# A change to a kernel

A Trainium2 kernel in Tile. Each change is traced through the code before it is run; then its result is given, and at the end why.

## The inputs

From the reference program:

~~~python
D_MODEL = 1024
BATCH = 1
SEQ = 512
DEPTH = 2
HEAD_DIM = 64
A_GROUPS = 4
A_WIDTH = A_GROUPS * HEAD_DIM
A_CHUNK = 128
B_HEADS = 4
B_WIDTH = B_HEADS * HEAD_DIM
RET_CHUNK = 128
ROPE_BASE = 10000.0
C_HEADS = 8
C_KV_HEADS = 2
C_WIDTH = C_HEADS * HEAD_DIM
C_KV_WIDTH = C_KV_HEADS * HEAD_DIM
CMP_BLOCK = 32
CMP_STRIDE = 16
SEL_BLOCK = 64
N_SEL = 8
WINDOW = 512
Q_BLOCK = 128
D_MIX = A_WIDTH + B_WIDTH + C_WIDTH
IN_COLS = 2 * A_WIDTH + 4 * B_WIDTH + C_WIDTH + 6 * C_KV_WIDTH + 3 * C_HEADS
D_FF = 2816
CONV_WIDTH = 3
DN_ALPHA = (2 * DEPTH) ** 0.25
DN_BETA = (8 * DEPTH) ** -0.25
LN_EPS = 1e-5
NEG = -1e30
BIG = 1e30
kernel_name = 'hymba_style_gmlp_retnet_nsa_deepnorm_block'
_first_inputs = setup_inputs
_narrow_inputs = setup_inputs
~~~

The reference program's inputs, by name, type and shape:

~~~text
x: float32 [1, 512, 1024]
c: float32 [1, 1024]
w_ada: float32 [2, 1024, 6144]
b_ada: float32 [2, 6144]
w_in: float32 [2, 1024, 2840]
a_ln_g: float32 [2, 4, 64]
a_ln_b: float32 [2, 4, 64]
a_ws: float32 [2, 4, 128, 128]
a_bs: float32 [2, 4, 128]
b_gn_g: float32 [2, 4, 64]
b_gn_b: float32 [2, 4, 64]
c_pos_k: float32 [2, 32, 64]
c_w1_k: float32 [2, 2048, 64]
c_w2_k: float32 [2, 64, 64]
c_pos_v: float32 [2, 32, 64]
c_w1_v: float32 [2, 2048, 64]
c_w2_v: float32 [2, 64, 64]
w_out: float32 [2, 1024, 1024]
ln1_g: float32 [2, 1024]
ln1_b: float32 [2, 1024]
w_up: float32 [2, 1024, 5632]
conv_w: float32 [2, 3, 5632]
conv_b: float32 [2, 5632]
w_down: float32 [2, 2816, 1024]
ln2_g: float32 [2, 1024]
ln2_b: float32 [2, 1024]
~~~

## The kernel

This version passes the check below. Parts that the changes do not touch are left out, as marked.

~~~python
import math
from contextlib import ExitStack
import numpy as np
import concourse.bass as bass
import concourse.tile as tile
from concourse import mybir
from concourse._compat import with_exitstack
F32 = mybir.dt.float32
F32R = mybir.dt.float32r
BF16 = mybir.dt.bfloat16
AF = mybir.ActivationFunctionType
OP = mybir.AluOpType
AX = mybir.AxisListType
P = 128
S = 512
D = 1024
NT = S // P
KD = D // P
L = 2
HD = 64
IN_COLS = 2840
DFF = 2816
NFF = DFF // P
EPS = 1e-5
ALPHA = (2 * L) ** 0.25
NEG = -1e30
NCMP = 31
PB = 5
C_ZA, C_QB, C_KB, C_VB, C_GB = 0, 512, 768, 1024, 1280
C_QC, C_KCM, C_VCM, C_KSL, C_VSL, C_KWN, C_VWN = 1536, 2048, 2176, 2304, 2432, 2560, 2688
_TABS = [("ident", P), ("cs", NT * 64), ("zx", 8), ("cdec", 2),
         ("m01", 32), ("gmask", P), ("vm", 2), ("cmask", P), ("mcmp", S)]
TAB = {}
# ... lines 34 to 37 left out
NTAB = _o
UNDO = [float(np.exp(-P * np.log1p(-np.exp2(-5.0 - h)))) for h in range(4)]
KTAB = TAB["cmask"][0]
def _tables():
    t = np.zeros((P, NTAB), np.float32)
    def put(name, a):
        a0, a1 = TAB[name]
        t[:, a0:a1] = np.asarray(a, np.float32).reshape(P, a1 - a0)
# ... lines 46 to 70 left out
class Weights:
    AHEAD = 2
    on_pool = ("rq", "rk", "rv", "rg", "wo")
    def __init__(self, nc, pool, jobs):
        self.nc, self.pool, self.jobs = nc, pool, jobs
        self.i = 0
        self.raw = {}
        self.parts = {}
        self.slots = {}
    def load(self, i):
        if i >= len(self.jobs) or i in self.raw or i in self.parts:
            return
        t = self.pool.tile([P, 1024], F32, tag="wraw", name="wraw", bufs=3)
        for view, src in self.jobs[i][2]:
            self.nc.sync.dma_start(view(t), src)
        self.raw[i] = t
    def split(self, i):
        if i >= len(self.jobs) or i in self.parts:
            return
        key, n, srcs = self.jobs[i]
        self.load(i)
        t = self.raw.pop(i)
        if n == "raw":
# ... lines 94 to 97 left out
        else:
            hi = self.pool.tile([P, 1024], F32R, tag="whi", name="whi", bufs=3)
            lo = self.pool.tile([P, 1024], F32R, tag="wlo", name="wlo", bufs=3)
# ... lines 101 to 109 left out
    def next(self, key, ahead=AHEAD, loads=3):
# ... lines 111 to 117 left out
        for j in range(i + 1, i + 1 + ahead):
            if j < len(self.jobs) and self.jobs[j][1] != "raw":
                for j2 in range(i + 1, j):
                    self.load(j2)
                self.split(j)
        for j in range(i + 1, i + 1 + loads - raw):
            self.load(j)
        return r
@with_exitstack
def tile_trunk(ctx, tc, I, tab, out, dbg=None, layers=L):
    nc = tc.nc
    V, A, G, T = nc.vector, nc.scalar, nc.gpsimd, nc.tensor
    const = ctx.enter_context(tc.tile_pool(name="const", bufs=1))
    wpool = ctx.enter_context(tc.tile_pool(name="w", bufs=2))
    pool = ctx.enter_context(tc.tile_pool(name="sb", bufs=1))
    psum = ctx.enter_context(tc.tile_pool(name="ps", bufs=8, space=bass.MemoryType.PSUM))
    def ps():
        return psum.tile([P, 512], F32, tag="ps", name="ps")
    def t2(dt=F32):
        return pool.tile([P, 512], dt, tag="t2", name="t2", bufs=4)
    def m4(name):
        return pool.tile([P, 1024], F32, tag="m4", name=name, bufs=5)
    def big(name, dt=F32):
        return pool.tile([P, 13 * P], dt, tag="big", name=name, bufs=4)
    def pt(dt=F32):
        return pool.tile([P, 512], dt, tag="p", name="pt", bufs=PB)
    def hA(name, dt=F32R):
        return pool.tile([P, 4, 512], dt, tag="hA", name=name, bufs=4)
    def hB(name, dt=F32R):
        return pool.tile([P, 4, 512], dt, tag="hB", name=name, bufs=4)
    def h4(name, dt=F32R):
        return pool.tile([P, 2, 512], dt, tag="h4", name=name, bufs=1)
    def load(dst, src):
        tc.keep_in_program_order(nc.sync.dma_start(dst, src))
    def show(name, ap):
        if dbg is not None and name in dbg:
            nc.sync.dma_start(dbg[name], ap)
    def mark(name):
        if dbg is not None and "_mark" in dbg:
            dbg["_mark"](nc, name)
    def sub(o, a, hi):
        V.tensor_tensor(o, a, hi.bitcast(F32), op=OP.subtract)
    jobs = []
    def in_src(l, c0, w):
        return I["w_in"][l].rearrange("(k p) n -> p k n", p=P)[:, :, c0:c0 + w]
    def job_cols(key, l, parts, k0=0, k1=KD):
        tot = sum(w for _, w in parts)
        kk = k1 - k0
        srcs = []
        off = 0
        for c0, w in parts:
            srcs.append((lambda t, off=off, w=w, tot=tot, kk=kk:
                         t[:, :kk * tot].rearrange("p (k n) -> p k n", k=kk)[:, :, off:off + w],
                         in_src(l, c0, w)[:, k0:k1, :]))
            off += w
        jobs.append((key, kk * tot, srcs))
    ADA_RUNS = {0: (0, D), 1: (3 * D, 4 * D), 2: (2 * D, 5 * D)}
    WO_EARLY = 1
    WO_ORDER = ([(cc, h) for h in range(2) for cc in range(WO_EARLY)] +
                [(cc, h) for cc in range(WO_EARLY, 4) for h in range(2)])
    ADA_AT = [n for n in range(4, 60) if n % 8 != 7]
    def ada_jobs(l, bank):
        wa = I["w_ada"][l].rearrange("(p k) n -> p k n", k=KD)
        return [(("ada", l, bank, k, h), "raw", [(lambda t: t[:, :D], wa[:, k, c0:c0 + D])])
                for k in range(KD) for h, c0 in enumerate(ADA_RUNS[bank])] + [None, None]
    def job_tm(key, l, parts):
        for h in range(2):
            job_cols(key + (h,), l, parts, 4 * h, 4 * h + 4)
    def job_rows(key, ap, r0, ncol, c0, nr):
        srcs = [(lambda t: t[:, :nr * ncol].rearrange("p (k n) -> p k n", k=nr),
                 ap[r0:r0 + nr * P, c0:c0 + ncol].rearrange("(k p) n -> p k n", p=P))]
        jobs.append((key, nr * ncol, srcs))
    VGK = ((0, 3), (3, 6), (6, 8))
# ... lines 191 to 226 left out
    cin = const.tile([P, KD], F32, name="cin")
    nc.sync.dma_start(cin, I["c"].rearrange("b (p k) -> p (b k)", k=KD))
    ce = const.tile([P, KD], F32, name="ce")
    A.activation(ce, cin, AF.Exp, scale=-1.0)
    V.tensor_scalar(ce, ce, 1.0, None, op0=OP.add)
    V.reciprocal(ce, ce)
    V.tensor_tensor(ce, ce, cin, op=OP.mult)
    tb = const.tile([P, KTAB], F32, name="tb")
    def tabv(name):
        a, b = TAB[name]
        return tb[:, a:b]
# ... lines 238 to 240 left out
    identb = const.tile([P, P], BF16, name="identb")
    cmaskb = const.tile([P, P], BF16, name="cmaskb")
    mcmpb = const.tile([P, S], BF16, name="mcmpb")
    mhalf = const.tile([P, 16], F32, name="mhalf")
    def tables():
        load(tb[:, P:], tab[:, P:KTAB])
        tm_, tm2 = t2()[:, :P], t2()
        load(tm_, tab[:, KTAB:KTAB + P])
        load(tm2, tab[:, KTAB + P:])
        G.tensor_copy(identb, ident)
        G.tensor_copy(cmaskb, tm_)
        G.tensor_copy(mcmpb, tm2)
        G.memset(mhalf, -0.5)
    ones = const.tile([P, 32], F32, name="ones")
    V.memset(ones, 1.0)
    ones_row = const.tile([1, P], F32, name="ones_row")
    V.memset(ones_row, 1.0)
    XA = const.tile([P, NT, D], F32, name="xa")
    X = [XA[:, t, :] for t in range(NT)]
    def bcast_row(dst, src):
        load(dst, src[None, :].to_broadcast([P, src.shape[0]]))
    def ada_bank(l, bank):
        pm = ps()
        bt = ada_bias(l, bank)
        for k in range(KD):
            for h in range(2):
                raw = ws.next(("ada", l, bank, k, h))
                for a2 in range(2):
                    a = 2 * h + a2
                    T.matmul(pm[32 * a:32 * a + 32, :], ce[:, k:k + 1].to_broadcast([P, 32]), raw[:, a2 * 512:(a2 + 1) * 512],
                             start=(k == 0), stop=(k == KD - 1), tile_position=(0, 32 * a))
                yield
        yield from ada_finish(l, bank, pm, bt)
    def ada_dve(l, bank):
# ... lines 275 to 288 left out
        for a in range(4):
            T.matmul(pm[32 * a:32 * a + 32, :], ones, accs[a // 2][:, (a % 2) * 512:(a % 2 + 1) * 512],
                     start=True, stop=True, tile_position=(0, 32 * a))
        yield
        yield from ada_finish(l, bank, pm, bt)
    def ada_bias(l, bank):
        bt = pool.tile([P, 512], F32, tag="adab", name="adab", bufs=1)
        for a in range(4):
            c0 = ADA_RUNS[bank][a // 2] + 512 * (a % 2)
            nc.gpsimd.dma_start(bt[32 * a:32 * a + 32, :], I["b_ada"][l][None, c0:c0 + 512].to_broadcast([32, 512]))
        return bt
    def ada_finish(l, bank, pm, bt):
        ms = pool.tile([P, 512], F32, tag="modg", name="modg", bufs=1) if bank == 2 else bt
        V.tensor_tensor(ms, pm, bt, op=OP.add)
        res = ms
        yield
        if bank != 2:
            pc = ps()
            for j in range(4):
                T.transpose(pc[:, j * P:(j + 1) * P], ms[:, j * P:(j + 1) * P], ident)
            res = pool.tile([P, 2, KD], F32, tag="modc", name="modc", bufs=3)
            V.tensor_copy(res.rearrange("p s (a j) -> p (s a) j", j=4),
                          pc.rearrange("p (j s x) -> p s j x", j=4, s=4)[:, :, :, 0])
            V.tensor_scalar(res[:, 1, :], res[:, 1, :], 1.0, None, op0=OP.add)
        ada_out[l, bank] = res
        yield
    ada_out = {}
    IN_HALVES = 4
    START_AT = 2
    SCALE_POOL = 0
    R_ENG = V
    FILL_RATE = 1.0
    N_ENG, N_ENG2 = V, V
    LAST = 4
    TC, TD, TE = 512, D, 512
    def ada_ahead(l):
        for bank in range(3):
            yield from ada_dve(l, bank)
    def run(g):
        for _ in g:
            pass
    def params(l):
        rows = t2()[:68, :P]
        for j, nm in enumerate(("ln1_g", "ln1_b", "ln2_g", "ln2_b")):
            nc.sync.dma_start(rows[8 * j:8 * j + 8, :], I[nm][l].rearrange("(k p) -> k p", p=P))
        for j, nm in enumerate(("c_pos_k", "c_pos_v")):
            nc.sync.dma_start(rows[32 + 16 * j:48 + 16 * j, :],
                              I[nm][l].rearrange("(m a) d -> m (a d)", a=2))
        nc.sync.dma_start(rows[64:68, :], I["a_bs"][l])
        cw = t2()[:44, :].rearrange("k (w p) -> k w p", w=4)
        nc.sync.dma_start(cw[:, 0:3, :], I["conv_w"][l].rearrange("w (k p) -> k w p", p=P))
        nc.sync.dma_start(cw[:, 3, :], I["conv_b"][l].rearrange("(k p) -> k p", p=P))
        pp = ps()
        T.transpose(pp[:, 0:68], rows, ident[:68, :68])
        for j in range(4):
            T.transpose(pp[:, 68 + 44 * j:112 + 44 * j], cw[:, j, :], ident[:44, :44])
        cols = pool.tile([P, 244], F32, tag="pcol", name="pcol", bufs=1)
        V.tensor_copy(cols, pp[:, :244])
        return dict(ln1g=cols[:, 0:8], ln1b=cols[:, 8:16], ln2g=cols[:, 16:24], ln2b=cols[:, 24:32],
                    pos=[cols[:, 32:48], cols[:, 48:64]], bs=cols[:, 64:68],
                    cw=cols[:, 68:244].rearrange("p (w k) -> p w k", w=4))
    def affine(mc, g=None, b=None):
        ab = pool.tile([P, 2, KD], F32, tag="ab", name="ab", bufs=1)
        if g is None:
            V.tensor_copy(ab[:, 0, :], mc[:, 1, :])
            V.tensor_copy(ab[:, 1, :], mc[:, 0, :])
        else:
            V.tensor_tensor(ab[:, 0, :], mc[:, 1, :], g, op=OP.mult)
            V.tensor_tensor(ab[:, 1, :], mc[:, 1, :], b, op=OP.mult)
            V.tensor_tensor(ab[:, 1, :], ab[:, 1, :], mc[:, 0, :], op=OP.add)
        return ab
    def to_h(t, src, ab, hh, hl):
        for q in range(2):
            pb = ps()
            for j in range(4):
                c = 4 * q + j
                T.transpose(pb[:, j * P:(j + 1) * P], src[:, c * P:(c + 1) * P], ident)
            h32 = t2()
            for j in range(4):
                c = 4 * q + j
                o, i = h32[:, j * P:(j + 1) * P], pb[:, j * P:(j + 1) * P]
                if j % 2:
                    A.activation(o, i, AF.Identity, bias=ab[:, 1, c:c + 1], scale=ab[:, 0, c:c + 1])
                else:
                    V.tensor_scalar(o, i, ab[:, 0, c:c + 1], ab[:, 1, c:c + 1], op0=OP.mult, op1=OP.add)
            hi = hh[q].rearrange("p j n -> p (j n)")[:, t * 512:(t + 1) * 512]
            A.copy(hi, h32)
            sub(hl[q].rearrange("p j n -> p (j n)")[:, t * 512:(t + 1) * 512], h32, hi)
    def mm3(o, lh, ll, rh, rl, first, last):
        T.matmul(o, lh, rh, start=first, stop=False)
        T.matmul(o, lh, rl, start=False, stop=False)
        T.matmul(o, ll, rh, start=False, stop=last)
    def hpart(h, k):
        return h[k // 4][:, k % 4, :]
    def htok(h, k, t0, t1):
        j = k % 4
        v = h[k // 4].rearrange("p j n -> p (j n)").rearrange("p (t j n) -> p t j n", t=NT, n=P)
        return v[:, t0, j, :] if t1 == t0 + 1 else v[:, t0:t1, j, :]
    def norm64(x, gt, bt_, eng):
        xg = x.rearrange("p (n d) -> p n d", d=HD)
        ng = 8
        st = pool.tile([P, 4, ng], F32, tag="nst", name="nst", bufs=2)
        V.reduce_sum(st[:, 0, :], xg, axis=AX.X)
        V.tensor_scalar(st[:, 1, :], st[:, 0, :], -1.0 / HD, None, op0=OP.mult)
        V.tensor_tensor(xg, xg, st[:, 1, :, None].to_broadcast([P, ng, HD]), op=OP.add)
        sq = t2()
        A.activation(sq, x, AF.Square)
        V.reduce_sum(st[:, 2, :], sq.rearrange("p (n d) -> p n d", d=HD), axis=AX.X)
        V.tensor_scalar(st[:, 2, :], st[:, 2, :], 1.0 / HD, EPS, op0=OP.mult, op1=OP.add)
        G.tensor_tensor(st[:, 3, :], st[:, 2, :], mhalf[:, :ng], op=OP.pow)
        V.tensor_tensor(xg, xg, st[:, 3, :, None].to_broadcast([P, ng, HD]), op=OP.mult)
        xn = x.rearrange("p (n f) -> p n f", f=256)
        eng.tensor_tensor(xn, xn, gt[:, None, :].to_broadcast([P, 2, 256]), op=OP.mult)
        eng.tensor_tensor(xn, xn, bt_[:, None, :].to_broadcast([P, 2, 256]), op=OP.add)
    def compress_load(l):
        w1 = []
        for nm in ("c_w1_k", "c_w1_v"):
            w = big("w1")[:, :1024].rearrange("p (m e) -> p m e", m=16)
            load(w, I[nm][l].rearrange("(m p) e -> p m e", p=P))
            w1.append(w)
        w2 = pool.tile([P, 2, 256], F32, tag="al", name="cw2", bufs=1)[:64, :, :P]
        load(w2[:, 0, 0:64], I["c_w2_k"][l])
        load(w2[:, 0, 64:128], I["c_w2_k"][l])
        load(w2[:, 1, 0:64], I["c_w2_v"][l])
        return w1, w2
    def compress_in(pk, pos):
        F = big("F")[:, :1024].rearrange("p (h g n m) -> p h g n m", h=2, g=2, n=32)
        for h in range(2):
            for g in range(2):
                for a in range(2):
                    src = pk[64 * g:64 * g + 64, :].rearrange("p (n m a) -> p a n m", n=32, a=2)[:, a]
                    V.tensor_tensor(F[64 * a:64 * a + 64, h, g], src,
                                    pos[64 * a:64 * a + 64, None, 8 * h:8 * h + 8].to_broadcast([64, 32, 8]),
                                    op=OP.add)
        return F
    def compress_mm(F, w1):
        pc = ps()
        for m in range(16):
            h = m // 8
            T.matmul(pc[:64, :62], w1[:, m, :], F[:, h, :, h:h + 31, m % 8], start=(m == 0), stop=(m == 15))
        return pc
    for l in range(layers):
        mark(f"{l}ada")
        if l == 0:
            hh = [hA("hh0"), hA("hh1")]
            hl = [hA("hl0"), hA("hl1")]
        else:
            hh, hl = nxt_h
        def hx(h, k, t0, t1):
            return htok(h, k, t0, t1) if l else hpart(h, k)[:, t0 * P:t1 * P]
        def fm(key, o, part=None, wt=None):
            wt = wt or ws.next(key)
            n0, n1 = (0, 512) if part is None else (256 * part, 256 * part + 256)
            for k in range(KD):
                c = slice(k * P, (k + 1) * P)
                oo = o[:, n0:n1].rearrange("p (t n) -> p t n", n=P) if l else o[:, n0:n1]
                mm3(oo, wt[0][:, c], wt[1][:, c], hx(hh, k, n0 // P, n1 // P), hx(hl, k, n0 // P, n1 // P),
                    k == 0 and n0 == 0, k == KD - 1 and n1 == 512)
            return wt
        def tm(wt, o, t, n, k0, k1, first, last):
            wh, wl = [w[:, :(k1 - k0) * n].rearrange("p (k n) -> p k n", n=n) for w in wt]
            for k in range(k0, k1):
                a, b = hx(hh, k, t, t + 1), hx(hl, k, t, t + 1)
                T.matmul(o, a, wh[:, k - k0, :], start=(first and k == 0), stop=False)
                T.matmul(o, a, wl[:, k - k0, :], start=False, stop=False)
                T.matmul(o, b, wh[:, k - k0, :], start=False, stop=(last and k == KD - 1))
        def tm_all(key, done):
            wts = []
            for tp in range(2):
                bank = ps()
                for h in range(2):
                    if not tp:
                        wts.append(ws.next(key + (h,)))
                    for s_ in range(2):
                        tm(wts[h], bank[:, s_ * 256:(s_ + 1) * 256], 2 * tp + s_, 256, 4 * h, 4 * h + 4,
                           s_ == 0, s_ == 1)
                        if h and s_:
                            done(tp, bank)
                        yield
        mark(f"{l}in")
        Q = [hB("q0"), hB("q1")] if l else None
        def put_q(r, pq):
            qa, qb = Q[0][:, r, :], Q[1][:, r, :]
            A.activation(qa[0:64], pq[0:64], AF.Copy, scale=HD ** -0.5)
            A.activation(qb[64:128], pq[64:128], AF.Copy, scale=HD ** -0.5)
            V.scalar_tensor_tensor(qa[64:128], pq[0:64], HD ** -0.5, qa[0:64].bitcast(F32),
                                   op0=OP.mult, op1=OP.subtract)
            V.scalar_tensor_tensor(qb[0:64], pq[64:128], HD ** -0.5, qb[64:128].bitcast(F32),
                                   op0=OP.mult, op1=OP.subtract)
        cmp_ps = []
        if l:
            par = next_par
            keys = [("kc", l), ("vc", l)] + [("q", l, r) for r in range(4)]
            banks, wts = [], []
            for j in range(IN_HALVES):
                if j == 2:
                    last_h()
                banks.append(ps())
                wts.append(fm(keys[j], banks[j], 0))
            if IN_HALVES <= 2:
                last_h()
            w1, w2 = compress_load(l)
            for j in range(6):
                if j < IN_HALVES:
                    fm(keys[j], banks[j], 1, wts[j])
                else:
                    banks.append(ps())
                    fm(keys[j], banks[j])
                if j < 2:
                    cmp_ps.append(compress_in(banks[j], par["pos"][j]))
                else:
                    put_q(j - 2, banks[j])
        else:
            ab = pool.tile([P, 2, KD], F32, tag="ab", name="ab", bufs=1)
            wa = I["w_ada"][0].rearrange("(p k) n -> p k n", k=KD)
            xv = I["x"][0].rearrange("(t p) d -> p t d", p=P)
            banks = [ps() for _ in range(6)]
            raws = {}
            def load_x(k):
                if k < KD:
                    c = slice(k * P, (k + 1) * P)
                    load(XA[:, :, c], xv[:, :, c])
            def load_a(k):
                if k < KD:
                    r = hB("a0", F32).rearrange("p a n -> p (a n)").rearrange("p (k s n) -> p k s n", k=KD, s=2)
                    for k0, k1 in ((0, 4), (4, 8)) if k == 0 else ((0, 8),):
                        for s_ in (1, 0):
                            load(r[:, k0:k1, s_, :], wa[:, k0:k1, s_ * D + k * P:s_ * D + (k + 1) * P])
                    raws[k] = r
            def start_acc(k):
                r = raws.pop(k)
                acc = pt()[:, :256].rearrange("p (s n) -> p s n", s=2)
                for k2 in range(KD):
                    if k2 == 0:
                        V.tensor_scalar(acc, r[:, 0], ce[:, 0:1], None, op0=OP.mult)
                    else:
                        V.scalar_tensor_tensor(acc, r[:, k2], ce[:, k2:k2 + 1], acc, op0=OP.mult, op1=OP.add)
                return acc
            def start_h(k, acc):
                pc = ps()
                for j, s_ in enumerate((1, 0)):
                    o = pc[:, j:j + 1]
                    T.matmul(o, (brow, brow2)[s_][:, k * P:(k + 1) * P], ones[0:1, 0:1], start=j == 0, stop=False)
                    if s_:
                        T.matmul(o, ones_row, ones[0:1, 0:1], start=False, stop=False)
                    T.matmul(o, acc[:, s_, :], ones[:, 0:1], start=False, stop=j == 1)
                V.tensor_copy(ab[:, :, k], pc[:, 0:2])
                h32 = t2()
                A.activation(h32, xT.pop(k), AF.Identity, bias=ab[:, 1, k:k + 1], scale=ab[:, 0, k:k + 1])
                A.copy(hpart(hh, k), h32)
                sub(hpart(hl, k), h32, hpart(hh, k))
            xT = {}
            def start_x(k):
                xT[k] = ps()
                for t in range(NT):
                    T.transpose(xT[k][:, t * P:(t + 1) * P], XA[:, t, k * P:(k + 1) * P], ident)
            load_a(0)
            load_x(0)
            brow = m4("brow")[0:1, :]
            brow2 = m4("brow")[0:1, :]
            load(brow, I["b_ada"][0][None, 0:D])
            load(brow2, I["b_ada"][0][None, D:2 * D])
            load_a(1)
            ws.load(0)
            load_x(1)
            load_a(2)
            ws.split(0)
            start_x(0)
            start_h(0, start_acc(0))
            for k in range(KD):
                if k + 1 < KD:
                    ws.load(k + 1)
                load_x(k + 2)
                load_a(k + 3)
                if k == KD - 2:
                    tables()
                wh, wl = ws.next(("s", k), 0, 0)
                if k + 1 < KD:
                    ws.split(k + 1)
                    acc = start_acc(k + 1)
                    start_x(k + 1)
                for j in range(6):
                    c = slice(j * P, (j + 1) * P)
                    mm3(banks[j], wh[:, c], wl[:, c], hpart(hh, k), hpart(hl, k), k == 0, k == KD - 1)
                    if j == START_AT and k + 1 < KD:
                        start_h(k + 1, acc)
            for t in range(NT):
                G.tensor_scalar(X[t], X[t], ALPHA, None, op0=OP.mult)
            par = params(l)
            w1, w2 = compress_load(l)
            for j in range(2):
                cmp_ps.append(compress_in(banks[4 + j], par["pos"][j]))
            Q = [hB("q0"), hB("q1")]
            for r in range(4):
                put_q(r, banks[r])
        PC, CS = [], []
        def cmp_scores(kc):
            for g in range(2):
                pc = ps()
                for r in range(4):
                    T.matmul(pc[32 * r:32 * r + 32, :], kc[:, g * 32:(g + 1) * 32], Q[g][:, r, :].bitcast(F32),
                             start=True, stop=True, tile_position=(0, 32 * r))
                CS.append(pool.tile([P, 512], F32, tag="yc", name="cs", bufs=2))
                V.tensor_tensor(CS[g], pc, mcmpb, op=OP.add)
        def cmp_softmax(tp):
            pc = ps()
            for ii in range(2):
                i = 2 * tp + ii
                for g in range(2):
                    T.transpose(pc[:, (2 * ii + g) * P:(2 * ii + g + 1) * P], CS[g][:, i * P:(i + 1) * P], ident)
            p = pt()
            p3 = p.rearrange("p (h n) -> p h n", n=32)
            s3 = pc.rearrange("p (h n) -> p h n", n=32)
            sm = pool.tile([P, 3, 16], F32, tag="csm", name="csm", bufs=2)
            V.reduce_max(sm[:, 0, :], s3, axis=AX.X, negate=True)
            V.tensor_tensor(p3, s3, sm[:, 0, :, None].to_broadcast([P, 16, 32]), op=OP.add)
            A.activation(p, p, AF.Exp)
            V.reduce_sum(sm[:, 1, :], p3, axis=AX.X)
            V.reciprocal(sm[:, 1, :], sm[:, 1, :])
            V.tensor_tensor(sm[:, 2, :].rearrange("p (i h) -> p i h", i=2),
                            sm[:, 1, :].rearrange("p (i h) -> p i h", i=2),
                            gates[:, 2 * tp:2 * tp + 2, :].rearrange("p i (h b) -> p i h b", b=3)[:, :, :, 0],
                            op=OP.mult)
            V.tensor_tensor(p3, p3, sm[:, 2, :, None].to_broadcast([P, 16, 32]), op=OP.mult)
            if tp == 0:
                V.tensor_tensor(p3[:, :8], p3[:, :8], tabv("m01")[:, None, :].to_broadcast([P, 8, 32]), op=OP.mult)
            return p
        def cmp_transpose(tp, p):
            if not PC:
                PC.extend(pool.tile([P, 512], F32, tag="pcT", name="pcT", bufs=2) for _ in range(2))
            pT = ps()
            for ii in range(2):
                for g in range(2):
                    T.transpose(pT[:, (2 * g + ii) * P:(2 * g + ii + 1) * P],
                                p[:, (2 * ii + g) * P:(2 * ii + g + 1) * P], ident)
            for g in range(2):
                A.copy(PC[g][:, tp * 256:(tp + 1) * 256], pT[:, g * 256:(g + 1) * 256])
        U, Vv = m4("U"), m4("Vv")
        for j, (nm, dst) in enumerate((("za0", U), ("za1", Vv))):
            run(tm_all((nm, l), lambda tp, pz, dst=dst: A.activation(
                dst[:, tp * 512:(tp + 1) * 512], pz, AF.Gelu_apprx_tanh)))
            if j == 0:
                hid = t2()[:64, :256].rearrange("p (g r n) -> p g r n", g=2, r=4)
                hk = pool.tile([64, 2, 32], F32, tag="hk", name="hk", bufs=1)
                G.memset(hid, 0.0)
                G.memset(hk, 0.0)
                pc = compress_mm(cmp_ps[0], w1[0])
                A.activation(hk[:, :, 0:31], pc[:64, :62].rearrange("p (g n) -> p g n", g=2), AF.Gelu_apprx_tanh)
                pc = compress_mm(cmp_ps[1], w1[1])
                for g in range(2):
                    A.activation(hid[:, g, :, 0:31],
                                 pc[:64, None, g * 31:(g + 1) * 31].to_broadcast([64, 4, 31]), AF.Gelu_apprx_tanh)
                pc = ps()
                T.matmul(pc[:, 0:64], w2[:, 0, :], hk.rearrange("p g n -> p (g n)"), start=True, stop=True)
                for g in range(2):
                    T.matmul(pc[:, 64 + 64 * g:128 + 64 * g], hid[:, g].rearrange("p r n -> p (r n)"),
                             w2[:, 1, 0:64], start=True, stop=True)
                kc = pool.tile([P, 64], F32, tag="kc", name="kc", bufs=1)
                A.copy(kc, pc[:, 0:64])
                vcs = pool.tile([P, 2, 2, HD], F32, tag="vcs", name="vcs", bufs=1)
                for g in range(2):
                    for s in range(2):
                        V.tensor_scalar(vcs[:, g, s, :], pc[:, 64 + 64 * g:128 + 64 * g],
                                        tabv("vm")[:, s:s + 1], None, op0=OP.mult)
                cmp_scores(kc)
        show(f"u{l}", U)
        VS = h4("vs", F32).rearrange("p b (t n) -> p b t n", t=NT)
        gates = pool.tile([P, NT, 24], F32, tag="gates", name="gates", bufs=1)
        pv = [ps() for _ in range(NT)]
        for k0, k1 in VGK:
            wt = ws.next(("vg", l, k0))
            for t in range(NT):
                tm(wt, pv[t][:, :280], t, 280, k0, k1, True, True)
        for t in range(NT):
            A.copy(VS[:, :, t, :], pv[t][:, :256].rearrange("p (b n) -> p b n", b=2))
            A.activation(gates[:, t, :], pv[t][:, 256:280], AF.Exp, scale=-1.0)
        gf = gates.rearrange("p t n -> p (t n)")
        V.tensor_scalar(gf, gf, 1.0, None, op0=OP.add)
        V.reciprocal(gf, gf)
        def gmlp():
            al = pool.tile([P, 2, 256], F32, tag="al", name="al", bufs=1)
            bcast_row(al[:, 0, :], I["a_ln_g"][l].rearrange("g d -> (g d)"))
            bcast_row(al[:, 1, :], I["a_ln_b"][l].rearrange("g d -> (g d)"))
            aw = t2()
            nc.sync.dma_start(aw.rearrange("p (g s) -> p g s", g=4), I["a_ws"][l].rearrange("g t s -> t g s"))
            for hf in range(2):
                norm64(Vv[:, hf * 512:(hf + 1) * 512], al[:, 0, :], al[:, 1, :], N_ENG)
                yield
            pw = ps()
            for g in range(4):
                T.transpose(pw[:, g * P:(g + 1) * P], aw[:, g * P:(g + 1) * P], ident)
            wT = t2()
            V.tensor_tensor(wT.rearrange("p (g t) -> p g t", g=4), pw.rearrange("p (g t) -> p g t", g=4),
                            tabv("gmask")[:, None, :].to_broadcast([P, 4, P]), op=OP.mult)
            yield
            uv = U.rearrange("p (c g d) -> p g c d", c=NT, g=4)
            vv = Vv.rearrange("p (c g d) -> p g c d", c=NT, g=4)
            for g in range(4):
                po = ps()
                T.matmul(po[:, :256].rearrange("p (c d) -> p c d", c=NT), wT[:, g * P:(g + 1) * P], vv[:, g],
                         start=True, stop=True)
                V.scalar_tensor_tensor(uv[:, g], po[:, :256].rearrange("p (c d) -> p c d", c=NT),
                                       par["bs"][:, g:g + 1], uv[:, g], op0=OP.add, op1=OP.mult)
                yield
        KH = hB("kh")
        KL = hB("kl")
        gm = gmlp()
        next(gm)
        cmp_p = [cmp_softmax(0)]
        next(gm)
        cmp_p.append(cmp_softmax(1))
        for b in range(2):
            pk = ps()
            fm(("k", l, b), pk)
            for g in range(2):
                rs = slice(64 * g, 64 * g + 64)
                ro = slice(64 - 64 * g, 128 - 64 * g)
                A.copy(KH[rs, 2 * b + g, :], pk[rs])
                A.copy(KH[ro, 2 * b + g, :], pk[rs])
                for r_ in (rs, ro):
                    sub(KL[r_, 2 * b + g, :], pk[rs], KH[rs, 2 * b + g, :])
            cmp_transpose(b, cmp_p[b])
            next(gm)
        run(gm)
        RB = {}
        def retention():
            bl = pool.tile([P, 2, 256], F32, tag="al", name="bl", bufs=1)
            bcast_row(bl[:, 0, :], I["b_gn_g"][l].rearrange("g d -> (g d)"))
            bcast_row(bl[:, 1, :], I["b_gn_b"][l].rearrange("g d -> (g d)"))
            R = [m4("rot").rearrange("p (c n) -> p c n", c=NT) for _ in range(2)]
            def rotate(pz, dst, c, zx):
                x = pz.rearrange("p (h s f) -> p h s f", h=4, s=2)
                t = t2()
                ta = t[:, :256].rearrange("p (h s f) -> p h s f", h=4, s=2)
                tb_ = t[:, 256:].rearrange("p (h s f) -> p h s f", h=4, s=2)
                cosb = cs[:, c, 0, None, :].to_broadcast([P, 4, 32])
                sinb = cs[:, c, 1, None, :].to_broadcast([P, 4, 32])
                V.tensor_tensor(ta[:, :, 0, :], x[:, :, 0, :], cosb, op=OP.mult)
                V.tensor_tensor(ta[:, :, 1, :], x[:, :, 0, :], sinb, op=OP.mult)
                V.tensor_tensor(tb_[:, :, 0, :], x[:, :, 1, :], sinb, op=OP.mult)
                V.tensor_tensor(tb_[:, :, 1, :], x[:, :, 1, :], cosb, op=OP.mult)
                d = dst.rearrange("p (h s f) -> p h s f", h=4, s=2)
                R_ENG.tensor_tensor(d[:, :, 0, :], ta[:, :, 0, :], tb_[:, :, 0, :], op=OP.subtract)
                R_ENG.tensor_tensor(d[:, :, 1, :], ta[:, :, 1, :], tb_[:, :, 1, :], op=OP.add)
                dh = dst.rearrange("p (h d) -> p h d", h=4)
                G.tensor_tensor(dh, dh, zx[:, :, None].to_broadcast([P, 4, HD]), op=OP.mult)
            zx = tabv("zx")
            for j, nm in enumerate(("rq", "rk")):
                def put(tp, pz, j=j):
                    for s in range(2):
                        rotate(pz[:, s * 256:(s + 1) * 256], R[j][:, 2 * tp + s, :], 2 * tp + s,
                               zx[:, 4 * j:4 * j + 4])
                yield from tm_all((nm, l), put)
            vb, gb = m4("vb"), m4("gb")
            yield from tm_all(("rv", l), lambda tp, pz: A.copy(vb[:, tp * 512:(tp + 1) * 512], pz))
            def put_g(tp, pz):
                d = gb[:, tp * 512:(tp + 1) * 512]
                A.activation(d, pz, AF.Exp, scale=-1.0)
                V.tensor_scalar(d, d, 1.0, None, op0=OP.add)
                V.reciprocal(d, d)
                V.tensor_tensor(d, d, pz, op=OP.mult)
# ... lines 750 to 752 left out
            st = pool.tile([P, 4, HD], F32, tag="state", name="state", bufs=1)
            G.memset(st, 0.0)
            cdec = tabv("cdec")
            for c in range(NT):
                vbc = vb[:, c * 256:(c + 1) * 256]
                pT = ps()
                for j in range(2):
                    for pr in range(2):
                        T.transpose(pT[:, (2 * j + pr) * P:(2 * j + pr + 1) * P],
                                    R[j][:, c, pr * P:(pr + 1) * P], ident)
                qkT = t2()
                A.copy(qkT, pT)
                yield
                sT = t2()
                sT4 = sT.rearrange("p (h n) -> p h n", h=4)
                for e in range(2):
                    pS = ps()
                    rs = slice(64 * e, 64 * e + 64)
                    for pr in range(2):
                        T.matmul(pS[:, pr * P:(pr + 1) * P], qkT[rs, (2 + pr) * P:(3 + pr) * P],
                                 qkT[rs, pr * P:(pr + 1) * P], start=True, stop=True)
                    for pr in range(2):
                        V.scalar_tensor_tensor(sT4[:, 2 * pr + e], pS[:, pr * P:(pr + 1) * P], UNDO[2 * pr + e],
                                               tabv("gmask"), op0=OP.mult, op1=OP.mult)
                if c < NT - 1:
                    pk = ps()
                    for h in range(4):
                        rs = slice(64 * (h % 2), 64 * (h % 2) + 64)
                        T.matmul(pk[rs, (h // 2) * HD:(h // 2 + 1) * HD], R[1][:, c, h * HD:(h + 1) * HD],
                                 vbc[:, h * HD:(h + 1) * HD], start=True, stop=True)
                yield
                po = ps()
                for h in range(4):
                    oo = po[:, h * HD:(h + 1) * HD]
                    T.matmul(oo, sT[:, h * P:(h + 1) * P], vbc[:, h * HD:(h + 1) * HD],
                             start=True, stop=(c == 0))
                    if c:
                        T.matmul(oo, qkT[:, (h // 2) * P:(h // 2 + 1) * P], st[:, h, :],
                                 start=False, stop=True)
                A.copy(o[:, c * 256:(c + 1) * 256], po[:, :256])
                if c < NT - 1:
# ... lines 794 to 809 left out
        YC = {}
        def scores(hp, b, i):
# ... lines 812 to 818 left out
            for e in range(2):
                qs = Q[g][:, 2 * (hp % 2) + e, i * P:(i + 1) * P]
                T.matmul(o[e], qs, KH[:, 2 * b + g, :n], start=True, stop=False)
                T.matmul(o[e], qs, KL[:, 2 * b + g, :n], start=False, stop=False)
                T.matmul(o[e][:, i * P:n], identb, cmaskb, start=False, stop=True)
            sm = pool.tile([P, 4, 2], F32, tag="sm", name="sm", bufs=4)
            if i <= 1:
                V.reduce_max(sm[:, 0, :], bank.rearrange("p (e n) -> p e n", e=2)[:, :, :n], axis=AX.X, negate=True)
            else:
                for e in range(2):
                    V.reduce_max(sm[:, 0, e:e + 1], o[e], axis=AX.X, negate=True)
            pp = [pt(), pt()]
            for e in range(2):
                A.activation(pp[e][:, :n], o[e], AF.Exp, bias=sm[:, 0, e:e + 1], accum_out=sm[:, 1, e:e + 1])
            V.reciprocal(sm[:, 2, :], sm[:, 1, :])
            for e in range(2):
                c = 3 * (2 * hp + e) + 1 + b
                if e < SCALE_POOL:
                    G.scalar_tensor_tensor(pp[e][:, :n], pp[e][:, :n], sm[:, 2, e:e + 1],
                                           gates[:, i, c:c + 1].to_broadcast([P, n]), op0=OP.mult, op1=OP.mult)
                else:
                    V.tensor_scalar(pp[e][:, :n], pp[e][:, :n], sm[:, 2, e:e + 1], gates[:, i, c:c + 1],
                                    op0=OP.mult, op1=OP.mult)
            return pp
        def scores0(hp):
            g = hp // 2
            bank = ps()
            for e in range(2):
                o = bank[:, e * 256:(e + 1) * 256].rearrange("p (b n) -> p b n", b=2)
                qs = Q[g][:, 2 * (hp % 2) + e, :P]
                T.matmul(o, qs, KH[:, g::2, :P], start=True, stop=False)
                T.matmul(o, qs, KL[:, g::2, :P], start=False, stop=False)
                T.matmul(o, identb, cmaskb[:, None, :].to_broadcast([P, 2, P]), start=False, stop=True)
            sm = pool.tile([P, 4, 2], F32, tag="sm", name="sm", bufs=4).rearrange("p (a c) b -> p a (c b)", a=2)
            b4 = bank.rearrange("p (j n) -> p j n", j=4)
            V.reduce_max(sm[:, 0, :], b4, axis=AX.X, negate=True)
            pp = pt().rearrange("p (j n) -> p j n", j=4)
            for j in range(4):
# ... lines 857 to 863 left out
        def transposes(i, pp, PT):
            for e in range(2):
                pb = ps()
                for j in range(i + 1):
                    T.transpose(pb[:, j * P:(j + 1) * P], pp[e][:, j * P:(j + 1) * P], ident)
                A.copy(PT[e][:, i:i + 3 * i + 1:3, :], pb[:, :(i + 1) * P].rearrange("p (j q) -> p j q", q=P))
        def pv_mm(hp, b, PT, po):
            g = hp // 2
            for j in range(NT):
                for e in range(2):
                    T.matmul(po[64 * e:64 * e + 64, j * P:], VS[:, b, j, 64 * g:64 * g + 64],
                             PT[e][:, 4 * j:4 * j + NT - j, :].rearrange("p a q -> p (a q)"),
                             start=(b == 0 and j == 0), stop=False, tile_position=(0, 64 * e))
            if b == 0:
                return
            rs = slice(64 * (hp % 2), 64 * (hp % 2) + 64)
            for e in range(2):
                T.matmul(po[64 * e:64 * e + 64, :], vcs[rs, g, e, :], PC[g][rs], start=False, stop=True,
                         tile_position=(64 * (hp % 2), 64 * e))
            YC[hp] = pool.tile([P, 512], F32, tag="yc", name="yc", bufs=2)
            A.copy(YC[hp], po)
        def attention():
            units = [(hp, b, i) for hp in range(4) for b in range(2) for i in range(NT)]
            LOOK = 2
            pend = {}
            PT = po = None
            for u, (hp, b, i) in enumerate(units):
# ... lines 891 to 897 left out
                if i == 0:
                    PT = [big("pT").rearrange("p (a q) -> p a q", q=P) for _ in range(2)]
# ... lines 900 to 932 left out
        def pair_slots(*tags):
            tg = iter(tags)
            shape = {"big": ([P, 13 * P], 4), "m4": ([P, 1024], 5)}
            def one():
                t = next(tg)
                return pool.tile(shape[t][0], F32R, tag=t, name="wx", bufs=shape[t][1])[:, :1024]
            return lambda: (one(), one())
# ... lines 940 to 942 left out
        wo = {}
        def wo_mm(cc, t, po, k0=0, k1=8, first=True, last=True):
            sl = slice(t * P, (t + 1) * P)
            for k in range(k0, k1):
                wh, wl = wo[cc, k // 4]
                mm3(po, hpart(yh, k)[:, sl], hpart(yl, k)[:, sl], wh[:, k % 4, :], wl[:, k % 4, :],
                    first and k == 0, last and k == 7)
        def wo_get(cc, hf, ahead=Weights.AHEAD):
            wo[cc, hf] = [w.rearrange("p (k n) -> p k n", k=4) for w in ws.next(("wo", l, cc, hf), ahead)]
        yh = yl = None
        def put_y(c, src):
            q, j = divmod(c, 4)
            A.copy(yh[q][:, j, :], src)
            sub(yl[q][:, j, :], src, yh[q][:, j, :])
# ... lines 957 to 985 left out
        def rows(l, goff, gname, bname, scale):
            gr = m4("grow")
            for a in range(2):
                G.partition_broadcast(gr[:, a * 512:(a + 1) * 512],
                                      ada_out[l, 2][32 * (goff + a):32 * (goff + a) + 1, :], channels=P)
            lg_, lb_ = m4("lg"), m4("lb")
            bcast_row(lg_, I[gname][l])
            bcast_row(lb_, I[bname][l])
            if scale != 1.0:
                for r in (lg_, lb_):
                    tc.keep_in_program_order(G.tensor_scalar(r, r, scale, None, op0=OP.mult))
            return gr, lg_, lb_
        def gains(t, lgr, lbr):
            tc.keep_in_program_order(G.tensor_tensor(X[t], X[t], lgr, op=OP.mult))
            G.tensor_tensor(X[t], X[t], lbr, op=OP.add)
        def resid(t, c0, n, o, gr, eng):
            tmp = t2()[:, :n]
            V.tensor_tensor(tmp, o, gr[:, c0:c0 + n], op=OP.mult)
            eng.tensor_tensor(X[t][:, c0:c0 + n], X[t][:, c0:c0 + n], tmp, op=OP.add)
        def stats(t, st, nst):
            mv = pool.tile([P, 4], F32, tag="mv", name="mv", bufs=4)
            V.bn_aggr(mv[:, 0:2], st[:, :nst, :])
            G.tensor_scalar(mv[:, 2:3], mv[:, 1:2], EPS, None, op0=OP.add)
            G.tensor_tensor(mv[:, 3:4], mv[:, 2:3], mhalf[:, 0:1], op=OP.pow)
            return mv
        def normalize(t, mv):
            V.tensor_scalar(X[t], X[t], mv[:, 0:1], mv[:, 3:4], op0=OP.subtract, op1=OP.mult)
# ... lines 1013 to 1017 left out
        bst = [pool.tile([P, 4, 6], F32, tag="bst", name="bst", bufs=4) for _ in range(NT)]
        for cc in range(WO_EARLY):
            wo_get(cc, 1)
            c = slice(cc * 256, (cc + 1) * 256)
            for tp in range(2):
                po = wo_ps.pop((cc, tp))
                for s_ in range(2):
                    wo_mm(cc, 2 * tp + s_, po[:, s_ * 256:(s_ + 1) * 256], 4, 8, False, s_ == 1)
                tmp = t2().rearrange("p (s n) -> p s n", s=2)
                V.tensor_tensor(tmp, po.rearrange("p (s n) -> p s n", s=2),
                                gr[:, None, c].to_broadcast([P, 2, 256]), op=OP.mult)
                xs = XA[:, 2 * tp:2 * tp + 2, c]
                G.tensor_tensor(xs, xs, tmp, op=OP.add)
# ... lines 1031 to 1055 left out
        GT = [hA(f"g{q}", F32) for q in range(4)]
        def gsl(ct):
            if ct < 16:
                return GT[ct // 4][:, ct % 4, :]
            return GX[(ct - 16) // 3][:, (ct - 16) % 3, :]
        GX = []
# ... lines 1062 to 1084 left out
        for ct in range(NFF):
# ... lines 1086 to 1089 left out
            for b in range(2):
                pa = pas[b]
                a = t2()
                cx = b * NFF + ct
                A.activation(a, pa, AF.Identity, bias=cwc[:, 3, cx:cx + 1], scale=cwc[:, 2, cx:cx + 1])
# ... lines 1095 to 1109 left out
        bst = [pool.tile([P, 4, 6], F32, tag="bst", name="bst", bufs=4) for _ in range(NT)]
        for ct in range(NFF - LAST, NFF):
            def slot():
                t = hB("wx").rearrange("p (h a) n -> p h (a n)", h=2)
                return t[:, 0, :], t[:, 1, :]
            ws.slots["dn", l, ct] = slot
        gtail = []
        def gsplit(ct):
            if ct <= NFF - LAST:
                gh, gl = pt(F32R), pt(F32R)
            else:
                if not gtail:
                    gtail.extend(big("gt", F32R)[:, :1536].rearrange("p (a n) -> p a n", a=3) for _ in range(2))
                gh, gl = [g[:, ct - (NFF - LAST) - 1, :] for g in gtail]
            A.copy(gh, gsl(ct))
            sub(gl, gsl(ct), gh)
            return gh, gl
        gs = {0: gsplit(0)}
        def down(t, half, ct, gp, wt, a=0, b=512):
            sl = slice(t * P, (t + 1) * P)
            wh, wl = [w[:, half * 512 + a:half * 512 + b] for w in wt]
            mm3(pd[t][half][:, a:b], gp[0][:, sl], gp[1][:, sl], wh, wl, ct == 0, ct == NFF - 1)
# ... lines 1132 to 1144 left out
        def finish(t, mv):
            to_h(t, X[t], ab, *nxt_h)
        def norm_act(t, mv, c0, c1):
            nb = pool.tile([P, 2], F32, tag="nb", name="nb", bufs=2)
            G.tensor_tensor(nb[:, 0:1], mv[:, 0:1], mv[:, 3:4], op=OP.mult)
            G.tensor_scalar(nb[:, 1:2], nb[:, 0:1], -1.0, None, op0=OP.mult)
            A.activation(X[t][:, c0:c1], X[t][:, c0:c1], AF.Identity, bias=nb[:, 1:2], scale=mv[:, 3:4])
        def row_op(eng, t, row, op, c0, c1):
            tc.keep_in_program_order(eng.tensor_tensor(X[t][:, c0:c1], X[t][:, c0:c1], row[:, c0:c1], op=op))
        def put(t, c0, c1):
            nc.sync.dma_start(out[0, t * P:(t + 1) * P, c0:c1], X[t][:, c0:c1])
# ... lines 1156 to 1201 left out
            def last_h(done=finish, gains=gains, lgr=lgr, lbr=lbr):
                done(NT - 1, None)
                for t in range(NT):
                    gains(t, lgr, lbr)
_INS = ['x', 'c', 'w_ada', 'b_ada', 'w_in', 'a_ln_g', 'a_ln_b', 'a_ws', 'a_bs', 'b_gn_g', 'b_gn_b',
        'c_pos_k', 'c_w1_k', 'c_w2_k', 'c_pos_v', 'c_w1_v', 'c_w2_v', 'w_out', 'ln1_g', 'ln1_b',
        'w_up', 'conv_w', 'conv_b', 'w_down', 'ln2_g', 'ln2_b']
_OUTS = [((1, S, D), 'float32')]
def kernel(**inputs):
# ... lines 1211 to 1214 left out
    for name in _INS:
        a = np.ascontiguousarray(inputs[name])
        arrays[f"in_{name}_dram"] = a
        ins[name] = nc.dram_tensor(f"in_{name}_dram", a.shape, mybir.dt.from_np(a.dtype), kind="ExternalInput").ap()
    tabs = _tables()
    arrays["in_tables_dram"] = tabs
    tab = nc.dram_tensor("in_tables_dram", tabs.shape, F32, kind="ExternalInput").ap()
    shape, dtype = _OUTS[0]
    out = nc.dram_tensor("out_0_dram", shape, mybir.dt.from_np(np.dtype(dtype)), kind="ExternalOutput").ap()
    with tile.TileContext(nc, schedule_with_timeline_sim=True) as tc:
        tile_trunk(tc, ins, tab, out)
    r = _run(nc, [arrays], core_ids=[0])
    return r.results[0]["out_0_dram"]
~~~

## The check

Each version is built for the chip and then run in the instruction-level simulator with its race detector on. The run must end, and the outputs must be finite and agree with the reference within bounds. A version can fail by a data race, a semaphore race, a deadlock, NaN or inf, wrong values, a read of memory that it has not written, or a refusal by the build. The simulator fills memory that was never written with NaN and refuses most reads of bytes that still belong to an earlier tile. Tile gives a tile its slot at its first write; tiles of one tag take their slots in the order in which the code first writes them, while other ready work may be reordered; a deadlock over slots is found when the kernel is built.

## Change 1, to the kernel above

~~~diff
--- before.py
+++ after.py
@@ -406,10 +406,10 @@
             w = big("w1")[:, :1024].rearrange("p (m e) -> p m e", m=16)
             load(w, I[nm][l].rearrange("(m p) e -> p m e", p=P))
             w1.append(w)
-        w2 = pool.tile([P, 2, 256], F32, tag="al", name="cw2", bufs=1)[:64, :, :P]
-        load(w2[:, 0, 0:64], I["c_w2_k"][l])
-        load(w2[:, 0, 64:128], I["c_w2_k"][l])
-        load(w2[:, 1, 0:64], I["c_w2_v"][l])
+        w2 = pool.tile([P, 2, 256], F32, tag="al", name="cw2", bufs=1)[:, 0, :P]
+        load(w2[0:64, 0:64], I["c_w2_k"][l])
+        load(w2[0:64, 64:128], I["c_w2_k"][l])
+        load(w2[64:128, 0:64], I["c_w2_v"][l])
         return w1, w2
     def compress_in(pk, pos):
         F = big("F")[:, :1024].rearrange("p (h g n m) -> p h g n m", h=2, g=2, n=32)
@@ -425,7 +425,9 @@
         pc = ps()
         for m in range(16):
             h = m // 8
-            T.matmul(pc[:64, :62], w1[:, m, :], F[:, h, :, h:h + 31, m % 8], start=(m == 0), stop=(m == 15))
+            for j in range(2):
+                T.matmul(pc[64 * j:64 * j + 64, :62], w1[j][:, m, :], F[j][:, h, :, h:h + 31, m % 8],
+                         start=(m == 0), stop=(m == 15), tile_position=(0, 64 * j))
         return pc
     for l in range(layers):
         mark(f"{l}ada")
@@ -628,21 +630,20 @@
             run(tm_all((nm, l), lambda tp, pz, dst=dst: A.activation(
                 dst[:, tp * 512:(tp + 1) * 512], pz, AF.Gelu_apprx_tanh)))
             if j == 0:
-                hid = t2()[:64, :256].rearrange("p (g r n) -> p g r n", g=2, r=4)
+                hid = t2()[64:128, :256].rearrange("p (g r n) -> p g r n", g=2, r=4)
                 hk = pool.tile([64, 2, 32], F32, tag="hk", name="hk", bufs=1)
                 G.memset(hid, 0.0)
                 G.memset(hk, 0.0)
-                pc = compress_mm(cmp_ps[0], w1[0])
+                pc = compress_mm(cmp_ps, w1)
                 A.activation(hk[:, :, 0:31], pc[:64, :62].rearrange("p (g n) -> p g n", g=2), AF.Gelu_apprx_tanh)
-                pc = compress_mm(cmp_ps[1], w1[1])
                 for g in range(2):
                     A.activation(hid[:, g, :, 0:31],
-                                 pc[:64, None, g * 31:(g + 1) * 31].to_broadcast([64, 4, 31]), AF.Gelu_apprx_tanh)
+                                 pc[64:128, None, g * 31:(g + 1) * 31].to_broadcast([64, 4, 31]), AF.Gelu_apprx_tanh)
                 pc = ps()
-                T.matmul(pc[:, 0:64], w2[:, 0, :], hk.rearrange("p g n -> p (g n)"), start=True, stop=True)
+                T.matmul(pc[:, 0:64], w2[0:64, :], hk.rearrange("p g n -> p (g n)"), start=True, stop=True)
                 for g in range(2):
                     T.matmul(pc[:, 64 + 64 * g:128 + 64 * g], hid[:, g].rearrange("p r n -> p (r n)"),
-                             w2[:, 1, 0:64], start=True, stop=True)
+                             w2[64:128, 0:64], start=True, stop=True, tile_position=(64, 0))
                 kc = pool.tile([P, 64], F32, tag="kc", name="kc", bufs=1)
                 A.copy(kc, pc[:, 0:64])
                 vcs = pool.tile([P, 2, 2, HD], F32, tag="vcs", name="vcs", bufs=1)
~~~

### Trace

1. The hunks, in order.
- Hunk 1, `compress_load`: the `cw2` view (tag `al`, bufs=1) changes from `[:64, :, :P]`, shape [64, 2, 128], to `[:, 0, :P]`, shape [128, 128]. The `c_w2_v` load moves to partitions 64–127, columns 0:64.
- Hunk 2, `compress_mm`: it takes the lists `F` and `w1`. Two accumulation groups are interleaved in one `ps` bank, j=0 on partitions 0–63 and j=1 on 64–127, columns 0:62, with `tile_position=(0, 64 * j)`.
- Hunk 3a: `hid` (tag `t2`) moves to partitions 64–127. One `compress_mm(cmp_ps, w1)` call replaces two, so one `ps()` allocation fewer. The Gelu for `hid` reads `pc[64:128]`.
- Hunk 3b, the second-stage `pc`: the key matmul takes `w2[0:64, :]`. The two value matmuls take `hid[:, g]` and `w2[64:128, 0:64]` with `tile_position=(64, 0)`. All three write one `ps` bank.

2. Are all bytes of `w2` that are read also written? Written: [0:64, 0:64], [0:64, 64:128], [64:128, 0:64]. Read: `w2[0:64, :]` = [0:64, 0:128] and `w2[64:128, 0:64]`. The corner [64:128, 64:128] is unwritten, and no printed line names it. The tile shape, tag and bufs are unchanged, so the slot and SBUF total stay the same. Both reads are covered.

3. Do the interleaved groups in `compress_mm` destroy each other's partial sums? The loop runs:
- m=0, j=0: start, `pc[0:64, :62]`, M=64, quadrants 0–1.
- m=0, j=1: start, `pc[64:128, :62]`, quadrants 2–3.
- m=8: h=1, `F[j][:, 1, :, 1:32, 0]`, no start.
- m=15, j=0 and j=1: stop, `F[j][:, 1, :, 1:32, 7]`.

The Trainium skill, "PSUM — Partial Sum Buffer", states that a first matmul clears the written-bits only on the quadrants it writes, and that groups in different quadrants of one bank are independent. The j=1 start leaves the bits of partitions 0–63 set, so m=1..15 accumulate for both groups. Both use row tile 0 with K=128 and differ only in column tile, 0 and 64, each matching the output's start partition. The sums survive.

4. Does needing both `F` and both `w1` at once exhaust tag `big`? `compress_load` takes two `big("w1")` and `compress_in` two `big("F")`: four tiles against `bufs=4`. In both the `l == 0` and `l > 0` branches all four are allocated before the `za0` loop. `F[1]` needs only its bank and `par["pos"][1]`, and no fifth `big` tile is printed before `big("pT")` in `attention`. The four slots hold them together. On tag `ps`, the merged bank is released by the three Gelu reads, none of which needs a later `ps` tile. No slot cycle is formed.

5. Who writes `hid` and `hk` before their reads? `G.memset(hid, 0.0)` covers partitions 64–127, columns 0:256, an SBUF target and so legal for GpSimd. The activations write `hid[:, g, :, 0:31]` from `pc[64:128, None, 0:31]` for g=0 and `31:62` for g=1, all written by the j=1 group. Input and output both start at partition 64. Column 31 of each r keeps its zero. `hk` reads `pc[:64, :62]`, the j=0 result. ScalarE is the only reader of that bank and reads after the m=15 matmuls through the tracked dependency. Values are as before.

6. Shapes and tile positions in the second stage.
- Key matmul: lhsT `w2[0:64, :]` [K=64, M=128], rhs `hk` [64, 64], both from partition 0. Row tile 0, PE rows 0–63. Output `pc[0:128, 0:64]`.
- Value g=0: lhsT `hid[:, 0]` [64, 128], rhs `w2[64:128, 0:64]`, both from partition 64. Row tile 64. Output `pc[0:128, 64:128]`.
- Value g=1: the same row tile, output `pc[0:128, 128:192]`.

The position (64, 0) agrees with operand start 64 and output start 0, and `pv_mm` already carries a row position of 64 with K=64. The operands are legal. Each matmul is start and stop, so clearing bits loses no data, and the arithmetic equals the old version.

7. Is the key matmul ordered against the value matmuls in that bank? All three write the single tile from `pc = ps()`, one 2 KiB bank, on all 128 partitions, so all four quadrants. Before the change all three sat on row tile 0. Now `T.matmul(pc[:, 0:64], w2[0:64, :], hk...)` is row tile 0 and its next TensorE neighbour in the code, `T.matmul(pc[:, 64:128], hid[:, 0], w2[64:128, 0:64], tile_position=(64, 0))`, is row tile 64, in the same 64-row by 128-column tiling. The Trainium skill, "TensorE: Matmul & The Clock Gate", describes matmuls in distinct row groups as running concurrently, starting a few nanoseconds apart. Program order on that queue therefore fixes start and end order but allows overlap. The PSUM page cited in step 3 adds that different row tiles may not access one bank at once, that software must synchronise them, and that disjoint columns do not help.

8. Does any line supply that synchronisation? The value matmul waits on ScalarE for `hid`, and on the DMA for `w2[64:128]`. The key matmul waits on ScalarE for `hk`, and on the DMAs for `w2[0:64]`. Neither reads what the other writes, and the columns 0:64 and 64:128 are disjoint, so no data dependency links them. Tile gives two TensorE instructions on one bank queue order only. The readers `A.copy(kc, pc[:, 0:64])` and the `vcs` products come after both. The `hid` Gelus run after the `hk` Gelu and may delay the value matmul in time, but that is not a wait on the key matmul's completion. Nothing closes it: two row tiles write the same bank and quadrants unordered.

9. How does the passing code treat row tiles? In `retention`, `pS = ps()` sits inside `for e in range(2)`, so rows 0–63 and rows 64–127 each get their own bank. In `pv_mm` the two `vcs` matmuls share one row position per call. The new code is the first printed place where row tiles 0 and 64 of the same tiling share a bank back to back. Parts of `attention`, `retention` and `scores` are left out and are not relied on.

10. Weighing. Steps 2 to 6 close: no unwritten read, no lost accumulation, no slot cycle, legal operands, unchanged values. One fault remains, from steps 7 and 8: a PSUM bank conflict between the row-0 key matmul and the row-64 value matmul in the second-stage `pc`, first met in layer 0 after `za0`. The missing order is structural and present on every schedule, unless a semaphore chain through interleaved work happens to separate the two. The forecast is a data race reported by the detector, with a pass as the main alternative.

Verdict before the run: it fails with a data race (chance of passing: 24 in 100).

### Result

The version failed with a data race.

~~~text
PsumBankConflict: PSUM bank conflict (core 0): PE WRITE(ps_787) and the earlier PE WRITE(ps_787) both use PSUM bank 4, partitions 0-31, and nothing orders them: the earlier instruction is PE instruction #350 and engine PE is only synchronized with PE instructions through #349. PSUM collision: two Tensor Engine matmuls from different row tiles (stationary operands at SBUF partitions 0 and 64, tiling mode 64x128) write the same PSUM bank quadrant (partitions 0-127 and 0-127) without ordering. The PE array runs different row tiles of one tiling mode concurrently; on trn2 this is NRT error 1004 (PSUM_COLLISION) at 4 or more fp32 columns per matmul and silently wrong sums at 1-2 columns.
Prior Instruction I-788 :  PE Matmult wait:S[Activation_49]>=49 out=[dt.float32@ps_787_set:[[512, 128], [1, 64]]] in=[dt.float32@hk_748_set:[[64, 64], [1, 64]], dt.float32@cw2_578_set:[[512, 64], [1, 128]]] start_tensor_calc=True stop_tensor_calc=True tile_size=(64, 128) tile_position=(0, 0)  update:S[PE_49]++1
Current Instruction I-789 :  PE Matmult wait:S[Activation_49]>=50 out=[dt.float32@ps_787_set+64:[[512, 128], [1, 64]]] in=[dt.float32@cw2_578_set+32768:[[512, 64], [1, 64]], dt.float32@t2_747_set+32768:[[512, 64], [1, 128]]] start_tensor_calc=True stop_tensor_calc=True tile_size=(64, 128) tile_position=(64, 0)  update:S[PE_49]++1
~~~

## Trying a fix

Step 7 found it. The message's I-788 is the key matmul on row tile 0 (`hk`, `cw2`), and I-789 is value g=0 on row tile 64 (`t2_747`, `hid`); both write `ps_787`, bank 4. Each row tile needs its own PSUM tile.

~~~diff
--- before.py
+++ after.py
@@ -642,6 +642,7 @@
                 pc = ps()
                 T.matmul(pc[:, 0:64], w2[0:64, :], hk.rearrange("p g n -> p (g n)"), start=True, stop=True)
+                pcv = ps()
                 for g in range(2):
-                    T.matmul(pc[:, 64 + 64 * g:128 + 64 * g], hid[:, g].rearrange("p r n -> p (r n)"),
+                    T.matmul(pcv[:, 64 + 64 * g:128 + 64 * g], hid[:, g].rearrange("p r n -> p (r n)"),
                              w2[64:128, 0:64], start=True, stop=True, tile_position=(64, 0))
                 kc = pool.tile([P, 64], F32, tag="kc", name="kc", bufs=1)
@@ -650,5 +651,5 @@
                 for g in range(2):
                     for s in range(2):
-                        V.tensor_scalar(vcs[:, g, s, :], pc[:, 64 + 64 * g:128 + 64 * g],
+                        V.tensor_scalar(vcs[:, g, s, :], pcv[:, 64 + 64 * g:128 + 64 * g],
                                         tabv("vm")[:, s:s + 1], None, op0=OP.mult)
                 cmp_scores(kc)
~~~

`pc` now holds only the row-0 key product and `pcv` only the two row-64 value products, so no bank has two row tiles. The new `ps()` replaces the allocation that the merged `compress_mm` saved: three in this block ahead of `cmp_scores(kc)`, as before change 1. Both tiles are live together, but their readers need no later bank, so a slot deadlock is unlikely. Columns 0:64 of `pcv` are never read. The remaining risk is a second fault hidden behind the first. Chance of passing: 88 in 100.

The patched version passed the check.

The pass confirms that no second fault hid behind the conflict, in the simulator only, since the patched version was not run on a chip. The patch cures the fault: the row tiles write separate banks and no wait is added. It keeps the merged `compress_mm` and the move of `hid`, and gives up only the `ps()` allocation that the change had saved. The printed code shows no other place to mend.

## Why change 1 failed

The deciding rule is in the message and in the Trainium skill, "PSUM — Partial Sum Buffer": different row tiles of one tiling mode must not write one bank and quadrant unsynchronised, even at disjoint columns. Before the change, all three matmuls took operands from partition 0 and so shared one row tile.

A run of the failing version on the chip would end with error 1004 when the two overlap (not run).

The trace in hindsight. Steps 7 and 8 decided it, and the message bears them out. Step 10's doubt is settled: no semaphore chain separates the two matmuls.

The patched version passes with `compress_load`, the interleaved `compress_mm` and the moved `hid` unchanged, so the simulator found no fault in these. Step 4 relied on no fifth `big` tile arising in left-out lines, and step 9 covers printed code only.

To carry over. When a change moves a matmul's operands to another start partition, and so to another row tile, list the other matmuls that write the same PSUM tile. Different row tiles of one tiling mode that would write the same quadrant of one bank need separate banks, or a wait on completion or an explicit drain between them, since queue order and disjoint columns do not separate them.
